# A change to a kernel

A Trainium2 kernel in Tile. Each change is traced through the code before it is run; then its result is given, and at the end why.

## The inputs

From the reference program:

~~~python
D_MODEL = 1024
BATCH = 1
SEQ = 512
DEPTH = 2
HEAD_DIM = 64
MIX_WIDTH = D_MODEL
FOX_HEADS = MIX_WIDTH // (4 * HEAD_DIM)
MOBA_HEADS = MIX_WIDTH // (4 * HEAD_DIM)
RWKV_HEADS = MIX_WIDTH // (2 * HEAD_DIM)
FOX_WIDTH = FOX_HEADS * HEAD_DIM
MOBA_WIDTH = MOBA_HEADS * HEAD_DIM
RWKV_WIDTH = RWKV_HEADS * HEAD_DIM
RWKV_DECAY_LORA = 64
RWKV_ICLR_LORA = 64
RWKV_GATE_LORA = 160
RWKV_GN_EPS = 64e-5
FOX_IN = 3 * FOX_WIDTH + FOX_HEADS
MOBA_IN = 3 * MOBA_WIDTH
RWKV_IN = 3 * RWKV_WIDTH + RWKV_DECAY_LORA + RWKV_ICLR_LORA + RWKV_GATE_LORA
IN_WIDTH = FOX_IN + MOBA_IN + RWKV_IN
FOX_QBLOCK = 128
MOBA_BLOCK = 256
MOBA_TOPK = 3
MOBA_QCHUNK = 32
ROPE_THETA = 500000.0
ROPE_DIM = HEAD_DIM // 4
FFN_DIM = 2816
MEM_LEN = 256
XATTN_HEADS = 4
XATTN_HEAD_DIM = 128
XATTN_WIDTH = XATTN_HEADS * XATTN_HEAD_DIM
NORM_EPS = 1e-6
kernel_name = 'hybrid_fox_rwkv7_moba_macaron'
~~~

The reference program's inputs, by name, type and shape:

~~~text
x: float32 [1, 512, 1024]
mem: float32 [1, 256, 1024]
positions: int32 [1, 512]
ffn1_norm: float32 [2, 1024]
ffn1_w_in: float32 [2, 1024, 5632]
ffn1_w_out: float32 [2, 2816, 1024]
mix_norm: float32 [2, 1024]
mix_w_in: float32 [2, 1024, 3364]
mix_w_out: float32 [2, 1024, 1024]
fox_f_bias: float32 [2, 4]
fox_q_gain: float32 [2, 64]
fox_k_gain: float32 [2, 64]
moba_q_gain: float32 [2, 64]
moba_k_gain: float32 [2, 64]
rwkv_mu: float32 [2, 1824]
rwkv_w0: float32 [2, 512]
rwkv_w2: float32 [2, 64, 512]
rwkv_a0: float32 [2, 512]
rwkv_a2: float32 [2, 64, 512]
rwkv_g2: float32 [2, 160, 512]
rwkv_k_k: float32 [2, 512]
rwkv_k_a: float32 [2, 512]
rwkv_r_k: float32 [2, 8, 64]
rwkv_ln_w: float32 [2, 512]
rwkv_ln_b: float32 [2, 512]
xattn_norm: float32 [2, 1024]
xattn_mem_norm: float32 [2, 1024]
xattn_w_q: float32 [2, 1024, 512]
xattn_w_kv: float32 [2, 1024, 1024]
xattn_q_gain: float32 [2, 128]
xattn_k_gain: float32 [2, 128]
xattn_w_out: float32 [2, 512, 1024]
ffn2_norm: float32 [2, 1024]
ffn2_w_in: float32 [2, 1024, 5632]
ffn2_w_out: float32 [2, 2816, 1024]
~~~

## The kernel

This version passes the check below. Parts that the changes do not touch are left out, as marked.

~~~python
import numpy as np
import concourse.bass as bass
from concourse import mybir
from concourse.masks import make_identity
F32 = mybir.dt.float32
F32R = mybir.dt.float32r
BF16 = mybir.dt.bfloat16
I32 = mybir.dt.int32
AF = mybir.ActivationFunctionType
ALU = mybir.AluOpType
AX = mybir.AxisListType
PSUM = bass.MemoryType.PSUM
P = 128
D = 1024
KC = D // P
# ... lines 16 to 21 stand in the diff
Z_LO = Z_R + 3 * 512
DECAY = float(np.exp(-0.5))
GN_EPS = 64e-5
# ... lines 25 to 39 left out
H = (slice(0, 64), slice(64, 128))
def c3(ap):
    return ap.rearrange("p (c t) -> p c t", c=8)
def f32(ap):
    return ap.bitcast(F32)
class TagPool:
    def __init__(self, pool, bufs):
        self.pool, self.bufs = pool, bufs
    def tile(self, shape, dtype, name, tag):
        return self.pool.tile(shape, dtype, name=name, tag=tag, bufs=self.bufs.get(tag, 1))
class Trunk:
    def __init__(self, tc, ins, out):
        self.tc, self.nc, self.ins, self.out = tc, tc.nc, ins, out
    def load_raw(self, src, kc, cols, dst=None, off=0):
# ... lines 54 to 58 left out
    def split(self, v, gain=None):
        nc = self.nc
        a, n = v.shape[1], v.shape[2]
        hi = self.wpool.tile([P, 1024], F32R, name="whi", tag="whi")
        lo = self.wpool.tile([P, 1024], F32R, name="wlo", tag="wlo")
# ... lines 64 to 69 left out
        mm = self.nc.tensor.matmul
        mm(ps, lh, rh, start=start, stop=False)
        mm(ps, lh, rl, start=False, stop=False)
        mm(ps, ll, rh, start=False, stop=stop)
    def setup(self, const):
        nc, ins = self.nc, self.ins
        self.ident = const.tile([P, P], F32, name="ident")
# ... lines 77 to 90 left out
    def load_params(self, pool, pspool):
        nc, ins = self.nc, self.ins
        n = self.nparam
        for l in range(DEPTH):
            st = pool.tile([P, P], F32, name="pstage", tag="pstage")
            nc.gpsimd.memset(st, 1.0)
            for name, o in self.poff.items():
                ap = ins[name][l]
                if len(ap.shape) == 2:
                    ap = ap.rearrange("a b -> (a b)")
                w = ap.shape[0]
                full = w // P
                if full:
# ... lines 104 to 109 stand in the diff
    def par(self, name, l, i=0):
        o = self.poff[name] + i
        return self.params[:, l, o:o + 1]
    def load_x(self, pool, pspool):
        nc = self.nc
        xin = self.ins['x'][0]
        toks = []
        for t in range(NT):
            xt = pool.tile([P, D], F32, name="xtok", tag="xtok")
# ... lines 119 to 123 left out
        ps = pspool.tile([P, 512], F32, name="psx", tag="st")
# ... lines 125 to 127 left out
    def norm_begin(self, name, l, pool):
        self.nrm = (name, l, pool)
        self.xh = self.xg.tile([P, KC, S], F32R, name="xh", tag="xh")
        self.xl = self.xg.tile([P, KC, S], F32R, name="xl", tag="xl")
        self.sqacc = pool.tile([P, S], F32, name="sqacc", tag="sqacc")
    def norm_chunk(self, m, pspool):
        nc = self.nc
        name, l, pool = self.nrm
        g = self.par(name, l, m)
        xm = self.x[:, m, :]
        nc.scalar.activation(self.xh[:, m, :], xm, AF.Copy, scale=g)
        nc.vector.scalar_tensor_tensor(self.xl[:, m, :], xm, g, f32(self.xh[:, m, :]), op0=ALU.mult, op1=ALU.subtract)
        if m == 0:
            nc.scalar.activation(self.sqacc, xm, AF.Square)
            return
        sq = pool.tile([P, S], F32, name="sq", tag="sq")
        nc.scalar.activation(sq, xm, AF.Square)
        if m < KC - 1:
            nc.gpsimd.tensor_tensor(self.sqacc, self.sqacc, sq, op=ALU.add)
            return
        ps = pspool.tile([P, 512], F32, name="psx", tag="st")
        for t in range(NT):
            c = slice(t * P, (t + 1) * P)
            nc.tensor.matmul(ps[:, t:t + 1], self.sqacc[:, c], self.ones[:, :1], start=True, stop=False)
            nc.tensor.matmul(ps[:, t:t + 1], sq[:, c], self.ones[:, :1], start=False, stop=True)
        ms = self.small.tile([P, NT], F32, name="ms", tag="ms")
        nc.vector.tensor_scalar(ms, ps[:, :NT], 1.0 / D, EPS, op0=ALU.mult, op1=ALU.add)
        self.rs = self.small.tile([P, NT], F32, name="rs", tag="rs")
        self.rsqrt(self.rs, ms)
        psb = pspool.tile([P, 512], F32, name="psx", tag="st")
        for t in range(NT):
            nc.tensor.transpose(psb[:, t * P:(t + 1) * P], self.rs[:, t:t + 1].to_broadcast([P, P]), self.ident)
        self.rsb = self.small.tile([P, S], F32, name="rsb", tag="rsb")
        nc.scalar.activation(self.rsb, psb, AF.Copy)
    def rsqrt(self, out, in_):
        self.nc.gpsimd.tensor_tensor(out, in_, self.mhalf.to_broadcast(list(in_.shape)), op=ALU.pow)
    def project_out(self, pspool, chunks, w, coef, after=None):
        nc = self.nc
        kc = w.shape[0] // P
        for u in range(4):
            raw = self.load_raw(w[:, u * 256:(u + 1) * 256], kc, 256)
            for j in range(2):
                m = 2 * u + j
                wh, wl = self.split(raw[:, :, j * P:(j + 1) * P])
                ps = pspool.tile([P, 512], F32, name="acc", tag="acc")
                for i, (k, h, lo) in enumerate(chunks):
                    self.three(ps, wh[:, k, :], wl[:, k, :], h, lo, i == 0, i == kc - 1)
                xm = self.x[:, m, :]
                nc.vector.scalar_tensor_tensor(xm, ps, coef, xm, op0=ALU.mult, op1=ALU.add)
                if after is not None:
                    after(m)
    def ffn(self, ap, sp, hpool, l, which, nxt):
        nc = self.nc
        w_in, w_out = self.ins[which + '_w_in'][l], self.ins[which + '_w_out'][l]
        xh, xl, rsb = self.xh, self.xl, self.rsb
        after = None
        for first, nu in ((0, 4), (4, 4), (8, 3)):
            chunks = []
            for u in range(first, first + nu):
                raws = [self.load_raw(w_in[:, o + u * 256:o + (u + 1) * 256], KC, 256) for o in (0, FF)]
                for j in range(2):
# ... lines 189 to 191 left out
                        ps = ap.tile([P, 512], F32, name="acc", tag="acc")
# ... lines 193 to 205 left out
                    chunks.append((len(chunks), th, tl))
            if first == 8:
                if nxt is None:
                    def after(m):
                        self.store_chunk(sp, hpool, m)
                else:
# ... lines 212 to 217 stand in the diff
        ps = pspool.tile([P, 512], F32, name="psx", tag="st")
        for t in range(NT):
            nc.tensor.transpose(ps[:, t * P:(t + 1) * P], self.x[:, m, t * P:(t + 1) * P], self.ident)
        o = pool.tile([P, S], F32, name="o", tag="g")
# ... lines 222 to 224 left out
    def make_masks(self, const, tmp):
# ... lines 226 to 242 left out
        t1 = tmp.tile([P, 64], F32, name="lmask1", tag="lmask1", bufs=1)
# ... lines 244 to 261 left out
        self.identb = const.tile([P, P], BF16, name="identb")
        nc.vector.tensor_copy(self.identb, self.ident)
        self.maskb = const.tile([P, P], BF16, name="maskb")
# ... lines 265 to 273 left out
        for sc in self.scP:
            self.nc.gpsimd.dma_start(sc.rearrange("h c s t -> (h c s t)").rearrange("(p n) -> p n", p=P), z)
    def derive_params(self, const):
        nc = self.nc
        d = self.dpar = const.tile([P, DEPTH, 13], F32, name="dpar")
        for l in range(DEPTH):
            for o, name in ((0, 'rwkv_w0'), (4, 'rwkv_a0')):
                nc.vector.tensor_scalar(d[:, l, o:o + 4], self.params[:, l, self.poff[name]:self.poff[name] + 4], 0.5, None,
# ... lines 282 to 289 stand in the diff
        nc.scalar.dma_start(pi, self.ins['positions'][0].rearrange("(t p) -> t p", p=P))
        pf = pool.tile([NT, P], F32, name="posf", tag="posf")
        nc.vector.tensor_copy(pf, pi)
        ps = pspool.tile([P, 512], F32, name="psx", tag="st")
        nc.tensor.transpose(ps[:, :NT], pf, self.ident[:NT, :NT])
        pos = pool.tile([P, NT], F32, name="pos", tag="pos")
# ... lines 296 to 303 left out
        src = ang
        for c in PI_PARTS:
            nc.vector.scalar_tensor_tensor(r[:, 0], k, -c, src, op0=ALU.mult, op1=ALU.add)
            src = r[:, 0]
        nc.vector.tensor_scalar(r[:, 1], r[:, 0], TWO_PI / 4, None, op0=ALU.add)
# ... lines 309 to 316 stand in the diff
            self.three(ps[:m], wh[:, k, :], wl[:, k, :], self.xh[:, k, :], self.xl[:, k, :], k == 0, k == KC - 1)
        return ps
    def shift(self, ps, m, mu, out):
        nc = self.nc
        z = self.rw.tile([P, S + 1], F32, name="zt", tag="zt")
        nc.gpsimd.memset(z[:m, 0:1], 0.0)
# ... lines 323 to 329 stand in the diff
        rawb = self.wpool.tile([P, KC * 256], F32, name="wraw", tag="wraw")[:, :KC * 36].rearrange("p (k n) -> p k n", k=KC)
        nc.sync.dma_start(rawb[:, :, 0:32], w[:, Z_LO + 256:Z_LO + 288].rearrange("(k p) n -> p k n", p=P))
        nc.sync.dma_start(rawb[:, :, 32:36], w[:, 768:772].rearrange("(k p) n -> p k n", p=P))
        self.tw = rw.tile([P, S], F32, name="tw", tag="tw")
        ps = self.zproj(ap, *self.split(raw[:, :, 0:P]), P)
        self.shift(ps, P, self.par('rwkv_mu', l, 12), self.tw)
        nc.scalar.activation(self.tw[0:64], self.tw[0:64], AF.Tanh)
        self.gs = []
        for i, m in ((0, P), (1, 32)):
            g = rw.tile([P, S], F32, name=f"gs{i}", tag=f"gs{i}")
            if i == 0:
# ... lines 341 to 352 stand in the diff
            nc.scalar.dma_start(fb[32:36, :], self.ins['fox_f_bias'][l].unsqueeze(1))
# ... lines 354 to 360 stand in the diff
        nc.vector.tensor_copy(f, pf[:, :16])
        e = rw.tile([P, 16], F32, name="fe", tag="fe")
        nc.vector.scalar_tensor_tensor(e, f, -1.0, f, op0=ALU.mult, op1=ALU.min)
        nc.scalar.activation(e, e, AF.Exp)
        q = rw.tile([P, 16], F32, name="fq", tag="fq")
# ... lines 366 to 368 left out
        t2 = rw.tile([P, 16], F32, name="ft", tag="ft")
        nc.vector.tensor_tensor(t2, e, e, op=ALU.mult)
        nc.vector.tensor_scalar(q, t2, 1.0 / 15, None, op0=ALU.mult)
        for d in (13, 11, 9, 7, 5, 3):
            nc.vector.scalar_tensor_tensor(q, q, 1.0 / d, t2, op0=ALU.add, op1=ALU.mult)
# ... lines 374 to 390 stand in the diff
        for i, nm in ((1, "k"), (0, "r"), (2, "v")):
            raw = self.load_raw(w[:, Z_R + i * 512 + hp * P:Z_R + i * 512 + hp * P + P], KC, P)
            pz = self.zproj(ap, *self.split(raw), P)
            out = rw.tile([P, S], F32, name="z" + nm, tag="z" + nm)
            self.shift(pz, P, self.par('rwkv_mu', l, 4 * i + hp), out)
            krv.append(out)
        return krv
    def rwkv_scaled(self, l, hp, krv, rp):
        nc, rw = self.nc, self.rw
        mm, tr = nc.tensor.matmul, nc.tensor.transpose
        ch = slice(hp * P, hp * P + P)
        k, r, v = krv
        st = {"v": v}
        def ps():
            return rp.tile([P, 512], F32, name="el", tag="el")
# ... lines 406 to 411 left out
        sq = e()
        nc.scalar.activation(sq, k, AF.Square, scale=kkg)
# ... lines 414 to 422 left out
        nc.scalar.activation(ld, pw, AF.Tanh, scale=0.5, bias=self.dpar[:, l, hp:hp + 1])
# ... lines 424 to 430 left out
        nc.scalar.activation(Di, L, AF.Exp, scale=-1.0)
        DC = st["DC"] = rw.tile([P, 8, 1], F32, name="DC", tag="DC")
# ... lines 433 to 436 left out
        nc.scalar.activation(a, pa, AF.Tanh, scale=0.5, bias=self.dpar[:, l, 4 + hp:5 + hp])
# ... lines 438 to 450 left out
        E = st["E"] = rw.tile([P, 8, 2, 64], F32, name="E", tag="E")
        B = st["B"] = rw.tile([P, 8, 2, 64], F32, name="B", tag="B")
# ... lines 453 to 458 left out
        R = st["R"] = rw.tile([P, 8, 64], F32, name="R", tag="R")
# ... lines 460 to 462 left out
        mm(pbn, self.blk, r, start=True, stop=True)
        nc.vector.tensor_tensor(v, v, pbn, op=ALU.mult)
        return st
    def rwkv_inverse(self, l, hp, st, rp):
        nc, rw = self.nc, self.rw
        mm, tr = nc.tensor.matmul, nc.tensor.transpose
        E, B, R, DC = st["E"], st["B"], st["R"], st["DC"]
        def ps(c=8):
            return rp.tile([P, 512], F32, name="t1", tag="t1").rearrange("p (c t) -> p c t", c=c)
# ... lines 472 to 477 left out
        scA, scP = self.scA[hp % 2], self.scP[hp % 2]
        for h in range(2):
            nc.sync.dma_start(scA[h].rearrange("c s t -> s c t"), G[H[h], h])
        A = rw.tile([64, 16, 16], F32, name="A16", tag="A16")
        for q in range(4):
# ... lines 483 to 489 stand in the diff
            nc.vector.tensor_tensor(tmp[:, 0:u, 0:n], A[:, 0:u, u:u + 1].to_broadcast([64, u, n]),
                                    I[:, u:u + 1, u:16].to_broadcast([64, u, n]), op=ALU.mult)
            nc.vector.tensor_tensor(I[:, 0:u, u:16], I[:, 0:u, u:16], tmp[:, 0:u, 0:n], op=ALU.subtract)
        for q in range(4):
            d = slice(16 * q, 16 * q + 16)
            nc.sync.dma_start(scP.rearrange("h c s t -> (h c) s t")[:, d, d], I[d])
        Pf = st["Pf"] = rw.tile([P, 8, 64], F32, name="Pf", tag="Pf")
# ... lines 497 to 499 left out
        N = st["N"] = rw.tile([P, 2, 8, 64], F32, name="N", tag="N")
# ... lines 501 to 506 left out
        nc.gpsimd.tensor_tensor(B2, B2, DC.to_broadcast([P, 8, P]), op=ALU.mult)
        BT = st["BT"] = rw.tile([P, 8, P], F32, name="BT", tag="BT")
        self.rwkv_rows(BT, B, ps)
        KV = st["KV"] = rw.tile([P, 8, P], F32, name="KV", tag="KV")
# ... lines 511 to 516 left out
        X = st["X"] = rw.tile([P, 8, 64], F32, name="X", tag="X")
        nc.scalar.activation(X, px, AF.Copy)
        def tk():
            return rw.tile([P, 8, 64], F32, name="tk1", tag="tk1")
# ... lines 521 to 547 left out
        nc.vector.tensor_tensor(Pf, Pf, p2, op=ALU.subtract)
        p4 = ps(16)
        V2 = rw.tile([P, 8, 32], F32, name="V2", tag="V2")
# ... lines 551 to 567 left out
    def rwkv_states(self, l, hp, st, rp):
        nc, rw = self.nc, self.rw
        mm, tr = nc.tensor.matmul, nc.tensor.transpose
        R, DC, N, BT, KV, X, Pf, bv = (st[n] for n in ("R", "DC", "N", "BT", "KV", "X", "Pf", "v"))
# ... lines 572 to 575 left out
        def ps(c=8):
            return rp.tile([P, 512], F32, name="t2", tag="t2").rearrange("p (c t) -> p c t", c=c)
        def tk():
            return rw.tile([P, 8, 64], F32, name="tk2", tag="tk2")
# ... lines 580 to 592 left out
        nc.gpsimd.tensor_tensor(Ac, self.id64.unsqueeze(1).to_broadcast([P, 8, 64]), DC.to_broadcast([P, 8, 64]), op=ALU.mult)
# ... lines 594 to 614 left out
        sm = rw.tile([P, 2, 2, NT], F32, name="sm", tag="sm")
# ... lines 616 to 628 left out
        nc.vector.tensor_reduce(var, y2, axis=AX.X, op=ALU.add)
        nc.vector.tensor_scalar(var, var, 1.0 / 64, GN_EPS, op0=ALU.mult, op1=ALU.add)
        self.rsqrt(var, var)
        nc.vector.tensor_tensor(yc, yc, var.unsqueeze(2).to_broadcast([P, 8, 64]), op=ALU.mult)
        pyt = ps(1)[:, 0, :]
        for t in range(NT):
            tr(pyt[:, t * P:(t + 1) * P], yc[:, 2 * t:2 * t + 2, :].rearrange("p a b -> p (a b)"), self.ident)
        out = self.yr[:, hp, :]
        nc.scalar.activation(out, pyt, AF.Identity, scale=self.par('rwkv_ln_w', l, hp), bias=self.par('rwkv_ln_b', l, hp))
        nc.gpsimd.tensor_tensor(out, out, bv, op=ALU.add)
        pgt = ps(1)[:, 0, :]
        mm(pgt, g2[:, 0, :], self.gs[0], start=True, stop=False)
        mm(pgt, g2[0:32, 1, :], self.gs[1][0:32], start=False, stop=True)
        nc.vector.tensor_tensor(out, out, pgt, op=ALU.mult)
    def ztok(self, w, col, us, ap, sink):
        for u in us:
            raw = self.load_raw(w[:, col + u * 256:col + (u + 1) * 256], KC, 256)
            parts = [self.split(raw[:, 4 * i:4 * i + 4, :]) for i in range(2)]
            pss = [ap.tile([P, 512], F32, name="acc", tag="acc") for _ in range(2)]
            for t in range(NT):
                o = pss[t // 2][:, (t % 2) * 256:(t % 2) * 256 + 256]
                for i, (wh, wl) in enumerate(parts):
                    for kk in range(4):
                        k = 4 * i + kk
                        a, b = self.xh[:, k, t * P:(t + 1) * P], self.xl[:, k, t * P:(t + 1) * P]
                        mm = self.nc.tensor.matmul
                        mm(o, a, wh[:, kk, :], start=k == 0, stop=False)
                        mm(o, b, wh[:, kk, :], start=False, stop=False)
# ... lines 657 to 689 stand in the diff
        nc.vector.tensor_reduce(mx, sp[:, :, :n], axis=AX.X, op=ALU.max)
        nc.vector.tensor_scalar(mx, mx, -scale, None, op0=ALU.mult)
        p = at.tile([P, 2, S], F32, name="p", tag="p")
        sm = at.tile([P, 2], F32, name="sm", tag="sm")
        for h in range(2):
# ... lines 695 to 755 stand in the diff
        self.rsqrt(ms, ms)
        for k in range(0, KC, 2):
            ps = bp.tile([P, 512], F32, name="acc", tag="acc")
# ... lines 759 to 761 left out
            for i in range(2):
                g = self.par('xattn_mem_norm', l, k + i)
                src = ps[:, i * 256:(i + 1) * 256]
# ... lines 765 to 767 left out
        kt = mt[:, :, 0:512]
        for u in range(4):
            raw = self.load_raw(w[:, u * 256:(u + 1) * 256], KC, 256)
            ps = bp.tile([P, 512], F32, name="acc", tag="acc")
            parts = [self.split(raw[:, 4 * i:4 * i + 4, :]) for i in range(2)]
            for t in range(2):
                for i, (wh, wl) in enumerate(parts):
                    for kk in range(4):
                        k = 4 * i + kk
                        self.three(ps[:, t * 256:(t + 1) * 256], mh[:, k, t * P:(t + 1) * P], ml[:, k, t * P:(t + 1) * P],
                                   wh[:, kk, :], wl[:, kk, :], k == 0, k == KC - 1)
            dst = kt if u < 2 else self.mv
            for t in range(2):
# ... lines 781 to 822 stand in the diff
        def sb(name, bufs=1):
# ... lines 824 to 893 stand in the diff
                                         self.ins['xattn_w_out'][l], 1.0, lambda m: self.norm_chunk(m, sp))
# ... lines 895 to 904 stand in the diff
                self.load_params(ld, ldp)
                self.make_masks(const, ld)
                self.make_scratch(ld)
                self.derive_params(const)
                self.rope_tables(const, ld, ldp)
# ... lines 910 to 913 left out
            for l in range(DEPTH):
                for which in ('ffn1', 'ffn2'):
# ... lines 916 to 918 left out
                    with tc.tile_pool(name="h", bufs=1, reuse_waits="tile") as hp_, \
                            tc.tile_pool(name="fp", bufs=6, space=PSUM, reuse_waits="tile") as fp, \
                            tc.tile_pool(name="fps", bufs=2, space=PSUM, reuse_waits="tile") as fps:
# ... lines 922 to 927 left out
    arrays, ins = {}, {}
# ... lines 929 to 931 left out
        ins[name] = nc.dram_tensor(f"in_{name}_dram", a.shape, mybir.dt.from_np(a.dtype), kind="ExternalInput").ap()
# ... lines 933 to 937 left out
~~~

## The check

Each version is built for the chip and then run in the instruction-level simulator with its race detector on. The run must end, and the outputs must be finite and agree with the reference within bounds. A version can fail by a data race, a semaphore race, a deadlock, NaN or inf, wrong values, a read of memory that it has not written, or a refusal by the build. The simulator fills memory that was never written with NaN and refuses most reads of bytes that still belong to an earlier tile. Tile gives a tile its slot at its first write; tiles of one tag take their slots in the order in which the code first writes them, while other ready work may be reordered; a deadlock over slots is found when the kernel is built.

## Change 1, to the kernel above

~~~diff
--- before.py
+++ after.py
@@ -16,6 +16,8 @@
 S = 512
 NT = S // P
 DEPTH = 2
+RW = {"e": 3, "tk1": 2, "tk2": 3, "zv": 2, "Pf": 2, "DC": 2}
+RP = {"acc": 2, "el": 1, "t1": 1, "t2": 2, "sp": 1}
 FF = 2816
 EPS = 1e-6
 Z_R = 772 + 768
@@ -104,6 +106,8 @@
                     nc.scalar.dma_start(st[o:o + full, :], ap[:full * P].rearrange("(r p) -> r p", p=P))
                 if w % P:
                     nc.scalar.dma_start(st[o + full:o + full + 1, :w % P], ap[full * P:].unsqueeze(0))
+                if w == 64:
+                    nc.scalar.dma_start(st[o:o + 1, 64:], ap.unsqueeze(0))
             ps = pspool.tile([P, 512], F32, name="psx", tag="st")
             nc.tensor.transpose(ps[:, :n], st[:n, :], self.ident[:n, :n])
             nc.vector.tensor_copy(self.params[:, l, :], ps[:, :n])
@@ -212,6 +216,8 @@
                     self.norm_begin(*nxt, hpool)
                     def after(m):
                         self.norm_chunk(m, sp)
+                        if which == 'ffn1':
+                            nc.sync.dma_start(self.scx[m], self.x[:, m, :])
             self.project_out(ap, chunks, w_out[first * 256:(first + nu) * 256, :], 0.5, after)
     def store_chunk(self, pspool, pool, m):
         nc = self.nc
@@ -282,8 +288,7 @@
                                         op0=ALU.mult)
             o = self.poff['rwkv_k_a']
             nc.vector.tensor_scalar(d[:, l, 8:12], self.params[:, l, o:o + 4], -1.0, 1.0, op0=ALU.mult, op1=ALU.add)
-            nc.vector.tensor_copy(d[:, l, 12:13], self.par('fox_q_gain', l))
-            nc.vector.tensor_scalar(d[0:64, l, 12:13], self.par('fox_q_gain', l)[0:64], 0.125, None, op0=ALU.mult)
+            nc.vector.tensor_scalar(d[:, l, 12:13], self.par('fox_q_gain', l), 0.125, None, op0=ALU.mult)
     def rope_tables(self, const, pool, pspool):
         nc = self.nc
         pi = pool.tile([NT, P], I32, name="posi", tag="posi")
@@ -309,8 +314,13 @@
         nc.vector.tensor_scalar(k, r[:, 1], TWO_PI / 2, None, op0=ALU.is_gt)
         nc.vector.scalar_tensor_tensor(r[:, 1], k, -TWO_PI, r[:, 1], op0=ALU.mult, op1=ALU.add)
         nc.vector.tensor_scalar(r, r, SAFE_PI, -SAFE_PI, op0=ALU.min, op1=ALU.max)
-        self.sc = const.tile([P, 2, NT, 8], F32, name="sc")
-        nc.scalar.activation(self.sc, r, AF.Sin)
+        sc = pool.tile([P, 2, NT, 8], F32, name="sc", tag="sc")
+        nc.scalar.activation(sc, r, AF.Sin)
+        self.sc = const.tile([P, 2, NT, 16], F32, name="sc16")
+        for i in range(2):
+            c = slice(8 * i, 8 * i + 8)
+            nc.vector.tensor_copy(self.sc[:, 0, :, c], sc[:, 1])
+            nc.vector.tensor_scalar(self.sc[:, 1, :, c], sc[:, 0], 2.0 * i - 1, None, op0=ALU.mult)
     def zproj(self, pspool, wh, wl, m):
         ps = pspool.tile([P, 512], F32, name="acc", tag="acc")
         for k in range(KC):
@@ -323,7 +333,7 @@
         nc.vector.tensor_tensor(z[:m, 1:], ps[:m], self.rsb[:m], op=ALU.mult)
         nc.gpsimd.tensor_tensor(out, z[:m, 0:S], z[:m, 1:], op=ALU.subtract)
         nc.vector.scalar_tensor_tensor(out, out, mu, z[:m, 1:], op0=ALU.mult, op1=ALU.add)
-    def rwkv_prep(self, l, ap):
+    def rwkv_prep(self, l, ap, rp, at, ab):
         nc, rw = self.nc, self.rw
         w = self.ins['mix_w_in'][l]
         raw = self.load_raw(w[:, Z_LO:Z_LO + 256], KC, 256)
@@ -341,12 +351,12 @@
                 ps = self.zproj(ap, *self.split(raw[:, :, P:2 * P]), P)
             else:
                 ps = self.zproj(ap, *self.split(rawb), 36)
-                self.fox_gates(l, ps, ap)
+                self.fox_gates(l, ps, rp, at, ab)
             self.shift(ps, m, self.par('rwkv_mu', l, 13 + i)[:m], g[:m])
             nc.scalar.activation(g[:m], g[:m], AF.Tanh, scale=0.5)
             nc.vector.tensor_scalar(g[:m], g[:m], 0.5, 0.5, op0=ALU.mult, op1=ALU.add)
             self.gs.append(g)
-    def fox_gates(self, l, ps, ap):
+    def fox_gates(self, l, ps, rp, at, ab):
         nc, rw = self.nc, self.rw
         fb = rw.tile([P, 1], F32, name="fb", tag="fb")
         with nc.allow_non_contiguous_dma(reason="four biases"):
@@ -354,7 +364,7 @@
         fz = rw.tile([P, S], F32, name="fz", tag="e")
         nc.vector.tensor_tensor(fz[32:36], ps[32:36], self.rsb[32:36], op=ALU.mult)
         nc.vector.tensor_scalar(fz[32:36], fz[32:36], fb[32:36], None, op0=ALU.add)
-        pf = ap.tile([P, 512], F32, name="acc", tag="acc")
+        pf = rp.tile([P, 512], F32, name="t1", tag="t1")
         for t in range(NT):
             nc.tensor.transpose(pf[:, t * 4:t * 4 + 4], fz[32:36, t * P:(t + 1) * P], self.ident[32:36, 32:36])
         f = rw.tile([P, 16], F32, name="f", tag="f")
@@ -374,17 +384,29 @@
         nc.vector.scalar_tensor_tensor(q, q, 1.0, e, op0=ALU.add, op1=ALU.mult)
         nc.vector.tensor_scalar(f, f, 0.0, None, op0=ALU.min)
         nc.vector.scalar_tensor_tensor(f, q, -2.0, f, op0=ALU.mult, op1=ALU.add)
-        pc = ap.tile([P, 512], F32, name="acc", tag="acc")
+        pc = rp.tile([P, 512], F32, name="t1", tag="t1")
         for t in range(NT):
             for u in range(t + 1):
                 nc.tensor.matmul(pc[:, t * 4:t * 4 + 4], self.upper if u == t else self.ones, f[:, u * 4:u * 4 + 4],
                                  start=u == 0, stop=u == t)
-        c = pc[:, :16].rearrange("p (t h) -> p t h", t=NT)
-        qk = self.fqk
-        nc.vector.tensor_copy(qk[:, :, 0:4, 64], c)
-        nc.gpsimd.memset(qk[:, :, 0:4, 65:66], 1.0)
-        nc.gpsimd.memset(qk[:, :, 4:8, 64:65], 1.0)
-        nc.vector.tensor_scalar(qk[:, :, 4:8, 65], c, -1.0, None, op0=ALU.mult)
+        cp = rw.tile([P, 3, 16], BF16, name="cp", tag="cp")
+        nc.vector.tensor_copy(f, pc[:, :16])
+        for i in range(3):
+            nc.vector.tensor_copy(cp[:, i], f)
+            if i < 2:
+                nc.vector.tensor_tensor(f, f, cp[:, i], op=ALU.subtract)
+        src = cp.rearrange("p i (t a h) -> p i t a h", t=NT, a=2)
+        for dst, o, sg in ((self.cq, 0, 1.0), (self.ck, 3, -1.0)):
+            pd = ab.tile([P, 2, 512], F32, name="sp", tag="sp")
+            for a in range(2):
+                tb = at.tile([P, NT, P], F32, name="p", tag="p" if a == 0 else "pT")
+                nc.gpsimd.memset(tb, 1.0)
+                for i in range(3):
+                    nc.vector.tensor_scalar(tb.rearrange("p t (h c) -> p t h c", h=2)[:, :, :, o + i], src[:, i, :, a, :], sg, None,
+                                            op0=ALU.mult)
+                for t in range(NT):
+                    nc.tensor.transpose(pd[:, a, t * P:(t + 1) * P], tb[:, t], self.ident)
+            nc.vector.tensor_copy(dst, pd)
     def rwkv_z(self, l, hp, ap):
         w, rw = self.ins['mix_w_in'][l], self.rw
         krv = []
@@ -483,7 +505,7 @@
             d = slice(16 * q, 16 * q + 16)
             nc.sync.dma_start(A[d], scA.rearrange("h c s t -> (h c) s t")[:, d, d])
         I = rw.tile([64, 16, 16], F32, name="P16", tag="P16")
-        tmp = rw.tile([64, 16, 16], F32, name="T16", tag="T16")
+        tmp = rw.tile([64, 16, 16], F32, name="T16", tag="V2")
         nc.vector.tensor_copy(I, self.id16[0:64])
         for u in range(15, 0, -1):
             n = 16 - u
@@ -657,33 +679,52 @@
                         mm(o, a, wl[:, kk, :], start=False, stop=k == KC - 1)
             for t in range(NT):
                 sink(t, pss[t // 2][:, (t % 2) * 256:(t % 2) * 256 + 256], u * 256, (u + 1) * 256)
-    def qkv(self, l, col, us, ap, qk, vt):
-        nc = self.nc
+    def values(self, l, col, ap, vt):
         def sink(t, ps, lo, hi):
-            i = lo // 256
-            dst = vt[:, t, :] if i == 2 else qk[:, t, 4 * i:4 * i + 4, 0:64]
-            nc.scalar.activation(dst, ps if i == 2 else ps.rearrange("p (h d) -> p h d", h=4), AF.Copy,
-                                 scale=self.rs[:, t:t + 1])
-        self.ztok(self.ins['mix_w_in'][l], col, us, ap, sink)
-    def head_rms(self, at, q3, n, d):
-        nc = self.nc
-        sq = at.tile([P, 512], F32, name="hsq", tag="hsq")
-        sq3 = sq[:, :n * d].rearrange("p (n d) -> p n d", n=n)
+            self.nc.scalar.activation(vt[:, t, :], ps, AF.Copy, scale=self.rs[:, t:t + 1])
+        self.ztok(self.ins['mix_w_in'][l], col, (2,), ap, sink)
+    def heads(self, w, col, u, ap, at, ab, dst, d, gain, pre=None):
+        nc = self.nc
+        n = NT * 256 // d
+        q = at.tile([P, NT, 256], F32, name="p", tag="p")
+        def sink(t, ps, lo, hi):
+            nc.scalar.activation(q[:, t, :], ps, AF.Copy, scale=self.rs[:, t:t + 1])
+        self.ztok(w, col, (u,), ap, sink)
+        def finish():
+            sq = at.tile([P, NT, 256], F32, name="pT", tag="pT")
+            self.head_rms(at, q.rearrange("p t (h d) -> p (t h) d", d=d), sq.rearrange("p t (h d) -> p (t h) d", d=d), n, d)
+            if pre is not None:
+                pre(q, sq)
+            ps = ab.tile([P, 2, 512], F32, name="sp", tag="sp")
+            for a in range(2):
+                for t in range(NT):
+                    nc.tensor.transpose(ps[:, a, t * P:(t + 1) * P], q[:, t, a * P:(a + 1) * P], self.ident)
+            if gain is None:
+                nc.vector.tensor_copy(dst, ps)
+            else:
+                nc.scalar.activation(dst, ps, AF.Copy, scale=gain)
+        return finish
+    def head_rms(self, at, q3, sq3, n, d):
+        nc = self.nc
         nc.gpsimd.tensor_tensor(sq3, q3, q3, op=ALU.mult)
-        r = at.tile([P, 8], F32, name="hr", tag="hr")
+        r = at.tile([P, 16], F32, name="hr", tag="hr")
         nc.vector.tensor_reduce(r[:, :n], sq3, axis=AX.X, op=ALU.add)
         nc.vector.tensor_scalar(r[:, :n], r[:, :n], 1.0 / d, EPS, op0=ALU.mult, op1=ALU.add)
         self.rsqrt(r[:, :n], r[:, :n])
         nc.vector.tensor_tensor(q3, q3, r[:, :n].unsqueeze(2).to_broadcast([P, n, d]), op=ALU.mult)
-    def rope(self, at, q, t):
-        nc = self.nc
-        x = q[:, :, 0:16].rearrange("p h (a b) -> p h a b", a=2)
-        cs = at.tile([P, 2, 8, 2, 8], F32, name="cs", tag="cs")
-        for i in range(2):
-            f = self.sc[:, 1 - i, t, :].unsqueeze(1).unsqueeze(1).to_broadcast([P, 8, 2, 8])
-            nc.vector.tensor_tensor(cs[:, i], x, f, op=ALU.mult)
-        nc.vector.tensor_tensor(x[:, :, 0, :], cs[:, 0, :, 0, :], cs[:, 1, :, 1, :], op=ALU.subtract)
-        nc.vector.tensor_tensor(x[:, :, 1, :], cs[:, 0, :, 1, :], cs[:, 1, :, 0, :], op=ALU.add)
+    def rope(self, l, i):
+        nc = self.nc
+        def pre(q, tmp):
+            nc.vector.tensor_tensor(q.rearrange("p t (h d) -> p (t h) d", d=64), q.rearrange("p t (h d) -> p (t h) d", d=64),
+                                    self.gm[:, i, :].unsqueeze(1).to_broadcast([P, 16, 64]), op=ALU.mult)
+            x = q.rearrange("p t (h d) -> p t h d", d=64)[:, :, :, 0:16]
+            m = tmp.rearrange("p t (i h d) -> p i t h d", i=4, d=16)
+            c, s = (self.sc[:, j].unsqueeze(2).to_broadcast([P, NT, 4, 16]) for j in range(2))
+            nc.vector.tensor_tensor(m[:, 0], x, c, op=ALU.mult)
+            nc.vector.tensor_tensor(m[:, 1, :, :, 0:8], x[:, :, :, 8:16], s[:, :, :, 0:8], op=ALU.mult)
+            nc.vector.tensor_tensor(m[:, 1, :, :, 8:16], x[:, :, :, 0:8], s[:, :, :, 8:16], op=ALU.mult)
+            nc.vector.tensor_tensor(x, m[:, 0], m[:, 1], op=ALU.add)
+        return pre
     def softmax_pt(self, at, bp, sp, n, scale=1.0):
         nc = self.nc
         mx = at.tile([P, 2], F32, name="mx", tag="mx")
@@ -695,61 +736,53 @@
             nc.scalar.activation(p[:, h, :n], sp[:, h, :n], AF.Exp, scale=scale, bias=mx[:, h:h + 1], accum_out=sm[:, h:h + 1])
         nc.vector.reciprocal(sm, sm)
         pT = at.tile([P, 2, S], F32, name="pT", tag="pT")
+        pt = bp.tile([P, 2, 512], F32, name="sp", tag="sp")
         for h in range(2):
             nc.vector.tensor_scalar(p[:, h, :n], p[:, h, :n], sm[:, h:h + 1], None, op0=ALU.mult)
-            pt = bp.tile([P, 512], F32, name="pt", tag="pt")
             for j in range(n // P):
-                nc.tensor.transpose(pt[:, j * P:(j + 1) * P], p[:, h, j * P:(j + 1) * P], self.ident)
+                nc.tensor.transpose(pt[:, h, j * P:(j + 1) * P], p[:, h, j * P:(j + 1) * P], self.ident)
             if h == 0:
-                nc.scalar.activation(pT[:, h, :n], pt[:, :n], AF.Copy)
+                nc.scalar.activation(pT[:, h, :n], pt[:, h, :n], AF.Copy)
             else:
-                nc.vector.tensor_copy(pT[:, h, :n], pt[:, :n])
+                nc.vector.tensor_copy(pT[:, h, :n], pt[:, h, :n])
         return pT.rearrange("p h (j q) -> p h j q", q=P)
-    def causal(self, l, at, bp, qk, vt, d, y0, prep):
+    def causal(self, at, bp, qT, kT, vt, t, pr, out, fox):
         nc = self.nc
         mm = nc.tensor.matmul
-        kT = at.tile([P, 4, S], F32, name="kT", tag="kT")
-        for t in range(NT):
-            self.head_rms(at, qk[:, t, :, 0:64], 8, 64)
-            gq, gk = prep(t)
-            qT = at.tile([P, 4, P], F32, name="qT", tag="qT")
-            for i in range(2):
-                ps = bp.tile([P, 512], F32, name="acc", tag="acc")
-                for h in range(4):
-                    nc.tensor.transpose(ps[0:d, h * P:(h + 1) * P], qk[:, t, 4 * i + h, :], self.ident)
-                src = ps[0:d].rearrange("p (h q) -> p h q", h=4)
-                if i == 0:
-                    nc.scalar.activation(qT[0:d], src, AF.Copy, scale=gq)
-                elif gk is None:
-                    nc.vector.tensor_copy(kT[0:d, :, t * P:(t + 1) * P], src)
-                else:
-                    nc.vector.tensor_scalar(kT[0:d, :, t * P:(t + 1) * P], src, gk, None, op0=ALU.mult)
-            n = (t + 1) * P
-            po = bp.tile([P, 512], F32, name="po", tag="po")
-            for pr in range(2):
-                sp = bp.tile([P, 2, 512], F32, name="sp", tag="sp")
-                for h in range(2):
-                    mm(sp[:, h, :n], qT[0:d, 2 * pr + h, :], kT[0:d, 2 * pr + h, :n], start=True, stop=False)
-                    mm(sp[:, h, t * P:n], self.identb, self.maskb, start=False, stop=True)
-                pT = self.softmax_pt(at, bp, sp, n)
-                for h in range(2):
-                    for j in range(t + 1):
-                        mm(po[64 * h:64 * h + 64, pr * P:(pr + 1) * P], vt[:, j, (2 * pr + h) * 64:(2 * pr + h + 1) * 64],
-                           pT[:, h, j, :], start=j == 0, stop=j == t)
-            src = po[:, :2 * P].rearrange("p (a q) -> p a q", a=2)
-            yh, yl = self.yh[:, y0:y0 + 2, t * P:(t + 1) * P], self.yl[:, y0:y0 + 2, t * P:(t + 1) * P]
-            nc.scalar.activation(yh, src, AF.Copy)
-            nc.vector.tensor_tensor(yl, src, f32(yh), op=ALU.subtract)
+        n = (t + 1) * P
+        tq = slice(t * P, n)
+        sp = bp.tile([P, 2, 512], F32, name="sp", tag="sp")
+        for h in range(2):
+            mm(sp[:, h, :n], qT[H[h], pr, tq], kT[H[h], pr, :n], start=True, stop=False)
+        if fox:
+            for h in range(2):
+                r = slice(64 * h, 64 * h + 6)
+                mm(sp[:, h, :n], self.cq[r, pr, tq], self.ck[r, pr, :n], start=False, stop=False)
+        for h in range(2):
+            mm(sp[:, h, tq], self.identb, self.maskb, start=False, stop=True)
+        pT = self.softmax_pt(at, bp, sp, n)
+        po = bp.tile([P, 2, 512], F32, name="sp", tag="sp")[:, 0] if bp.bufs.get("po") is None else \
+            bp.tile([P, 512], F32, name="po", tag="po")
+        for h in range(2):
+            c = slice((2 * pr + h) * 64, (2 * pr + h + 1) * 64)
+            for j in range(t + 1):
+                mm(po[H[h], :P], vt[:, j, c], pT[:, h, j, :], start=j == 0, stop=j == t)
+        out(po[:, :P])
+    def split_y(self, src, k, c):
+        nc = self.nc
+        nc.scalar.activation(self.yh[:, k, c], src, AF.Copy)
+        nc.vector.tensor_tensor(self.yl[:, k, c], src, f32(self.yh[:, k, c]), op=ALU.subtract)
     def mem_kv(self, l, kv, at, bp):
         nc = self.nc
         self.mkT = kv.tile([P, 4, 256], F32, name="mkT", tag="mkT")
         self.mv = kv.tile([P, 2, 512], F32, name="mv", tag="mv")
-        mt = at.tile([P, 2, D], F32, name="mt", tag="mt")
-        mh = at.tile([P, KC, 256], F32R, name="mh", tag="mh")
-        ml = at.tile([P, KC, 256], F32R, name="ml", tag="ml")
+        mhl = self.xg.tile([P, 2, KC, 256], F32R, name="mhl", tag="xh")
+        mh, ml = mhl[:, 0], mhl[:, 1]
+        mtk = self.xg.tile([P, 2, 2, D], F32, name="mtk", tag="xl")
+        mt = mtk[:, 0]
         ms = at.tile([P, 2], F32, name="mms", tag="mms")
         nc.scalar.dma_start(mt, self.ins['mem'][0].rearrange("(t p) d -> p t d", p=P))
-        sq = mh.rearrange("p k n -> p (k n)")[:, :D]
+        sq = mtk[:, 1, 0]
         for t in range(2):
             nc.scalar.activation(sq, mt[:, t, :], AF.Square, accum_out=ms[:, t:t + 1])
         nc.vector.tensor_scalar(ms, ms, 1.0 / D, EPS, op0=ALU.mult, op1=ALU.add)
@@ -781,42 +814,39 @@
                 nc.scalar.activation(dst[:, t, (u % 2) * 256:(u % 2) * 256 + 256], ps[:, t * 256:(t + 1) * 256], AF.Copy,
                                      scale=ms[:, t:t + 1])
         for t in range(2):
-            self.head_rms(at, kt[:, t, :].rearrange("p (h d) -> p h d", h=4), 4, P)
+            self.head_rms(at, kt[:, t, :].rearrange("p (h d) -> p h d", h=4),
+                          mtk[:, 1, 1, t * 512:(t + 1) * 512].rearrange("p (h d) -> p h d", h=4), 4, P)
             ps = bp.tile([P, 512], F32, name="acc", tag="acc")
             for h in range(4):
                 nc.tensor.transpose(ps[:, h * P:(h + 1) * P], kt[:, t, h * P:(h + 1) * P], self.ident)
             nc.vector.tensor_scalar(self.mkT[:, :, t * P:(t + 1) * P], ps.rearrange("p (h k) -> p h k", h=4),
                                     self.par('xattn_k_gain', l), None, op0=ALU.mult)
-    def xattn(self, l, xp, ap, bp):
+    def xattn(self, l, xp, bp):
         nc = self.nc
         mm = nc.tensor.matmul
-        q = xp.tile([P, NT, 512], F32, name="xq", tag="xq")
-        def sink(t, ps, lo, hi):
-            nc.scalar.activation(q[:, t, lo:hi], ps, AF.Copy, scale=self.rs[:, t:t + 1])
-        self.ztok(self.ins['xattn_w_q'][l], 0, range(2), ap, sink)
         oh = xp.tile([P, 4, S], F32R, name="oh", tag="oh")
         ol = xp.tile([P, 4, S], F32R, name="ol", tag="ol")
-        for t in range(NT):
-            self.head_rms(xp, q[:, t, :].rearrange("p (h d) -> p h d", h=4), 4, P)
-            ps = bp.tile([P, 512], F32, name="pt", tag="pt")
-            for h in range(4):
-                nc.tensor.transpose(ps[:, h * P:(h + 1) * P], q[:, t, h * P:(h + 1) * P], self.ident)
-            qT = xp.tile([P, 512], F32, name="xqT", tag="xqT")
-            nc.scalar.activation(qT, ps, AF.Copy, scale=self.par('xattn_q_gain', l))
-            po = bp.tile([P, 512], F32, name="po", tag="po")
-            for pr in range(2):
+        qTs, fin = [], []
+        for u in range(2):
+            qTs.append(xp.tile([P, 2, S], F32, name="xqT", tag="xqT"))
+            fin.append(self.heads(self.ins['xattn_w_q'][l], 0, u, bp, xp, bp, qTs[u], P, self.par('xattn_q_gain', l)))
+        for u in range(2):
+            fin[u]()
+            for t in range(NT):
+                tq = slice(t * P, (t + 1) * P)
                 sp = bp.tile([P, 2, 512], F32, name="sp", tag="sp")
                 for i in range(2):
-                    h = 2 * pr + i
-                    mm(sp[:, i, :256], qT[:, h * P:(h + 1) * P], self.mkT[:, h, :], start=True, stop=True)
+                    mm(sp[:, i, :256], qTs[u][:, i, tq], self.mkT[:, 2 * u + i, :], start=True, stop=True)
                 pT = self.softmax_pt(xp, bp, sp, 256, scale=P ** -0.5)
+                po = bp.tile([P, 512], F32, name="po", tag="po")
                 for i in range(2):
-                    h = 2 * pr + i
+                    h = 2 * u + i
                     for j in range(2):
-                        mm(po[:, h * P:(h + 1) * P], self.mv[:, j, h * P:(h + 1) * P], pT[:, i, j, :], start=j == 0, stop=j == 1)
-            src = po.rearrange("p (h q) -> p h q", h=4)
-            nc.scalar.activation(oh[:, :, t * P:(t + 1) * P], src, AF.Copy)
-            nc.vector.tensor_tensor(ol[:, :, t * P:(t + 1) * P], src, f32(oh[:, :, t * P:(t + 1) * P]), op=ALU.subtract)
+                        mm(po[:, i * P:(i + 1) * P], self.mv[:, j, h * P:(h + 1) * P], pT[:, i, j, :], start=j == 0, stop=j == 1)
+                src = po[:, :256].rearrange("p (h q) -> p h q", h=2)
+                o = oh[:, 2 * u:2 * u + 2, tq]
+                nc.scalar.activation(o, src, AF.Copy)
+                nc.vector.tensor_tensor(ol[:, 2 * u:2 * u + 2, tq], src, f32(o), op=ALU.subtract)
         return oh, ol
     def mixer_and_xattn(self, l):
         tc, nc = self.tc, self.nc
@@ -824,70 +854,96 @@
             return tc.tile_pool(name=name, bufs=bufs, reuse_waits="tile")
         def pp(name, bufs=1):
             return tc.tile_pool(name=name, bufs=bufs, space=PSUM, reuse_waits="tile")
+        xt = self.xp.tile([P, KC, S], F32, name="qkT", tag="x")
+        fq, fk, mq, mk = (xt[:, 2 * i:2 * i + 2, :] for i in range(4))
         with sb("raw") as raw:
-            self.fqk = raw.tile([P, NT, 8, 66], F32, name="fqk", tag="fqk")
-            mqk = raw.tile([P, NT, 8, 64], F32, name="mqk", tag="mqk")
             fv = raw.tile([P, NT, 256], F32, name="fv", tag="fv")
             mv = raw.tile([P, NT, 256], F32, name="mvv", tag="mvv")
-            self.yr = raw.tile([P, 4, S], F32, name="yr", tag="yr")
-            with sb("rw") as rw_, pp("zp", 2) as ap, pp("rp", 1) as rp_:
-                rp = TagPool(rp_, {"el": 1, "t1": 2, "t2": 3})
-                self.rw = TagPool(rw_, {"e": 3, "tk1": 2, "tk2": 4, "zv": 2, "Pf": 2, "DC": 2})
-                self.rwkv_prep(l, ap)
-                fox = lambda *us: self.qkv(l, 0, us, ap, self.fqk, fv)
-                moba = lambda *us: self.qkv(l, 772, us, ap, mqk, mv)
+            self.yr = raw.tile([P, 6, S], F32, name="yr", tag="yr")
+            self.cq = raw.tile([P, 2, S], BF16, name="cq", tag="cq")
+            self.ck = raw.tile([P, 2, S], BF16, name="ck", tag="ck")
+            self.gm = raw.tile([P, 2, 64], F32, name="gm", tag="gm")
+            for i, nm in enumerate(('moba_q_gain', 'moba_k_gain')):
+                nc.scalar.dma_start(self.gm[:, i, :], self.ins[nm][l].unsqueeze(0).to_broadcast([P, 64]))
+            nc.vector.tensor_scalar(self.gm[:, 0, :], self.gm[:, 0, :], 0.125, None, op0=ALU.mult)
+            with sb("rw") as rw_, pp("rp", 1) as rp_:
+                rp = TagPool(rp_, RP)
+                self.rw = at = TagPool(rw_, RW)
+                w = self.ins['mix_w_in'][l]
                 st, inv = {}, {}
-                def scaled(hp):
-                    st[hp] = self.rwkv_scaled(l, hp, self.rwkv_z(l, hp, ap), rp)
+                def scaled(hp, z=None):
+                    st[hp] = self.rwkv_scaled(l, hp, z or self.rwkv_z(l, hp, rp), rp)
                     inv[hp] = self.rwkv_inverse(l, hp, st[hp], rp)
                     next(inv[hp])
                 def rest(hp):
                     for _ in inv[hp]:
                         pass
-                fill = [lambda: fox(0, 1), lambda: (fox(2), moba(0)), lambda: moba(1, 2)]
-                scaled(0)
+                def fox(t, pr):
+                    self.causal(at, rp, fq, fk, fv, t, pr,
+                                lambda ps: nc.scalar.activation(self.yr[:, pr, t * P:(t + 1) * P], ps, AF.Copy), True)
+                z0 = self.rwkv_z(l, 0, rp)
+                self.rwkv_prep(l, rp, rp, at, rp)
+                scaled(0, z0)
+                f0 = self.heads(w, 0, 0, rp, at, rp, fq, 64, self.dpar[:, l, 12:13])
                 rest(0)
-                for hp in range(4):
-                    if hp < 3:
-                        scaled(hp + 1)
-                    self.rwkv_states(l, hp, st[hp], rp)
-                    if hp < 3:
-                        fill[hp]()
-                        rest(hp + 1)
+                f0()
+                scaled(1)
+                f0 = self.heads(w, 0, 1, rp, at, rp, fk, 64, self.par('fox_k_gain', l))
+                self.rwkv_states(l, 0, st[0], rp)
+                f0()
+                self.values(l, 0, rp, fv)
+                rest(1)
+                scaled(2)
+                fox(0, 0)
+                self.rwkv_states(l, 1, st[1], rp)
+                fox(0, 1)
+                fox(1, 0)
+                f0 = self.heads(w, 772, 0, rp, at, rp, mq, 64, None, self.rope(l, 0))
+                rest(2)
+                f0()
+                scaled(3)
+                fox(1, 1)
+                fox(2, 0)
+                self.rwkv_states(l, 2, st[2], rp)
+                f0 = self.heads(w, 772, 1, rp, at, rp, mk, 64, None, self.rope(l, 1))
+                rest(3)
+                f0()
+                self.values(l, 772, rp, mv)
+                fox(2, 1)
+                self.rwkv_states(l, 3, st[3], rp)
+                fox(3, 0)
+                fox(3, 1)
             with sb("kv") as kv:
-                with sb("yy") as yy:
+                yy_ = sb("yy")
+                yy = yy_.__enter__()
+                with pp("bp") as bp_:
                     self.yh = yy.tile([P, KC, S], F32R, name="yh", tag="yh")
                     self.yl = yy.tile([P, KC, S], F32R, name="yl", tag="yl")
-                    with tc.tile_pool(name="bp", bufs=1, space=PSUM, reuse_waits="tile") as bp_:
-                        bp = TagPool(bp_, {"acc": 2, "pt": 1, "po": 1, "sp": 2})
-                        with sb("at") as at:
-                            gm = at.tile([P, 2, 64], F32, name="gm", tag="gm")
-                            for i, nm in enumerate(('moba_q_gain', 'moba_k_gain')):
-                                nc.scalar.dma_start(gm[:, i, :], self.ins[nm][l].unsqueeze(0).to_broadcast([P, 64]))
-                            nc.vector.tensor_scalar(gm[:, 0, :], gm[:, 0, :], 0.125, None, op0=ALU.mult)
-                            self.causal(l, at, bp, self.fqk, fv, 66, 0,
-                                        lambda t: (self.dpar[0:66, l, 12:13], self.par('fox_k_gain', l)[0:66]))
-                            for j in range(4):
-                                nc.scalar.activation(self.yh[:, 2 + j, :], self.yr[:, j, :], AF.Copy)
-                                nc.gpsimd.tensor_tensor(self.yl[:, 2 + j, :], self.yr[:, j, :], f32(self.yh[:, 2 + j, :]), op=ALU.subtract)
-                            def prep(t):
-                                for i in range(2):
-                                    v = mqk[:, t, 4 * i:4 * i + 4, :]
-                                    nc.vector.tensor_tensor(v, v, gm[:, i, :].unsqueeze(1).to_broadcast([P, 4, 64]), op=ALU.mult)
-                                self.rope(at, mqk[:, t], t)
-                                return 1.0, None
-                            self.causal(l, at, bp, mqk, mv, 64, 6, prep)
-                        with sb("mem") as mp:
-                            self.mem_kv(l, kv, mp, bp)
-                    with sb("sq") as sqp, pp("wo", 4) as ap, pp("wos", 2) as sp:
-                        self.norm_begin('xattn_norm', l, sqp)
-                        self.project_out(ap, [(k, self.yh[:, k, :], self.yl[:, k, :]) for k in (2, 3, 4, 5, 0, 1, 6, 7)],
-                                         self.ins['mix_w_out'][l], 1.0, lambda m: self.norm_chunk(m, sp))
-                with sb("xp") as xp:
-                    with pp("xa", 1) as xa_, pp("xb", 1) as xb_:
-                        xa = TagPool(xa_, {"acc": 2})
-                        xb = TagPool(xb_, {"pt": 1, "po": 1, "sp": 2})
-                        oh, ol = self.xattn(l, xp, xa, xb)
+                    bp = TagPool(bp_, {"acc": 1, "po": 1, "sp": 3})
+                    with sb("at") as at_:
+                        at = TagPool(at_, {"p": 2, "pT": 2, "mx": 2, "sm": 2, "hr": 2})
+                        def step(t, pr):
+                            self.causal(at, bp, mq, mk, mv, t, pr,
+                                        lambda ps: self.split_y(ps, 6 + pr, slice(t * P, (t + 1) * P)), False)
+                        for j, k in enumerate((0, 1, 2, 3, 4, 5)):
+                            nc.scalar.activation(self.yh[:, k, :], self.yr[:, j, :], AF.Copy)
+                            nc.gpsimd.tensor_tensor(self.yl[:, k, :], self.yr[:, j, :], f32(self.yh[:, k, :]), op=ALU.subtract)
+                        for t in range(NT):
+                            for pr in range(2):
+                                step(t, pr)
+                        self.mem_kv(l, kv, at, bp)
+                with sb("sq") as sqp, pp("wo", 4) as ap, pp("wos", 2) as sp:
+                    self.x = self.xp.tile([P, KC, S], F32, name="x", tag="x")
+                    for m in range(KC):
+                        nc.sync.dma_start(self.x[:, m, :], self.scx[m])
+                    self.norm_begin('xattn_norm', l, sqp)
+                    self.project_out(ap, [(k, self.yh[:, k, :], self.yl[:, k, :]) for k in (2, 3, 4, 5, 0, 1, 6, 7)],
+                                     self.ins['mix_w_out'][l], 1.0, lambda m: self.norm_chunk(m, sp))
+                yy_.__exit__(None, None, None)
+                with sb("xa") as xa_:
+                    xp = TagPool(xa_, {"p": 3, "pT": 2, "mx": 2, "sm": 2, "hr": 2, "xqT": 2})
+                    with pp("xb", 1) as xb_:
+                        oh, ol = self.xattn(l, xp, TagPool(xb_, {"acc": 2, "po": 2, "sp": 2}))
                     with sb("sq") as sqp, pp("wo", 4) as ap, pp("wos", 2) as sp:
                         self.norm_begin('ffn2_norm', l, sqp)
                         self.project_out(ap, [(k, oh[:, k, :], ol[:, k, :]) for k in range(4)],
@@ -895,10 +951,12 @@
     def run(self):
         tc, nc = self.tc, self.nc
         with tc.tile_pool(name="const", bufs=1) as const, tc.tile_pool(name="xg", bufs=1) as self.xg, \
+                tc.tile_pool(name="xs", bufs=1) as self.xp, \
                 tc.tile_pool(name="small", bufs=1) as self.small, tc.tile_pool(name="w", bufs=1) as wp:
             self.wpool = TagPool(wp, {"wraw": 2, "whi": 3, "wlo": 3})
             self.setup(const)
-            self.x = const.tile([P, KC, S], F32, name="x")
+            self.x = self.xp.tile([P, KC, S], F32, name="x", tag="x")
+            self.scx = self.tc.dram_tile([KC, P, S], F32, name="scx")
             with tc.tile_pool(name="ld", bufs=4, reuse_waits="tile") as ld, \
                     tc.tile_pool(name="ldp", bufs=2, space=PSUM, reuse_waits="tile") as ldp:
                 toks = self.load_x(ld, ldp)
~~~

### Trace

1. Hunks in order.
- RW and RP: slot counts move to constants (t1 2 to 1, t2 3 to 2, tk2 4 to 3, new sp 1).
- load_params: a width-64 parameter is also loaded into columns 64 to 127.
- ffn: in ffn1, each x chunk is stored to scx[m].
- derive_params: dpar column 12 becomes gain times 0.125 on all partitions.
- rope_tables: self.sc becomes [P, 2, NT, 16].
- rwkv_prep, fox_gates: pf and pc move to t1; cumulative gates go as three BF16 parts into cq and ck.
- rwkv_inverse: tmp takes tag V2.
- values, heads, head_rms, rope: q in "p", scratch in "pT", transposes in PSUM "sp".
- softmax_pt: pt becomes a two-bank sp tile.
- causal: one (t, pr) step; output goes through out.
- mem_kv: temporaries in tags xh and xl.
- xattn: two halves of 256 columns.
- mixer_and_xattn: x's slot holds qkT; yr is [P, 6, S]; the order is new; x is reloaded from scx.
- run: pool xs and DRAM tile scx.

2. PSUM banks. In rp: acc 2 + el 1 + t1 1 + t2 2 + sp 1 of two banks = 8. In bp: acc 1 + po 1 + sp 3 x 2 = 8. In xb: acc 2 + po 2 + sp 2 x 2 = 8. wo and wos use 4 + 2 after bp or xb has closed. The Trainium skill gives 8 banks per partition, so all fit.

3. Gate rows. Does each K=6 operand find written rows? `tb` is set to 1.0 throughout. For cq, columns o+i = 0, 1, 2 of each 64-group take the parts and 3, 4, 5 remain 1. For ck, columns 3, 4, 5 take the negated parts and 0, 1, 2 remain 1. The product sums to c_q - c_k. `r = slice(64 * h, 64 * h + 6)` starts at 0 or 64, both legal row positions. src[:, i, :, a, :] is [P, 4, 2], as is the destination. This holds.

4. Can one sp slot in rp deadlock in causal? sp is written by matmuls and last read by the two Exp activations. pt is first written after p exists, and is last read by the pT copies. po, also sp since RP has no "po", is first written after pT. Each predecessor ends before its successor begins. In SBUF, "p" has one slot. heads(0, 0) holds it across rest(0), heads(0, 1) across states(0), and the MoBA calls across rest(2) and rest(3); no fox call lies between any heads call and its f0(). No cycle appears here.

5. V2 sharing: tmp is [64,16,16], 1,024 bytes, and V2 is [P,8,32], 1,024 bytes. tmp ends with the subtraction loop, before V2's tile call in the same generator. The next tmp comes after rest(hp). V2's last reader and the t1, t2 and tk2 users are partly in left-out lines, so the lower counts cannot be fully traced.

6. Heads and rope shapes. For d=64, n = 4 x 256 / 64 = 16, matching hr [P,16]; for d=128, n = 8. In rope, tmp splits as i=4, h=4, d=16, and m[:, 0] is [P,4,4,16] like x. Table row 1 is -sin for columns 0 to 7 and +sin for 8 to 15, giving x1 cos - x2 sin and x2 cos + x1 sin. Correct.

7. x's slot. qkT shares the single tag "x", so its first write follows the last read of x, including the scx stores. The later x tile is filled by eight DMAs, m = 0 to 7, from scx, each stored in ffn1 after its chunk was updated. No unwritten byte there.

8. mem_kv: mhl is 2 x 8 x 256 x 4 = 16,384 bytes, as xh is; mtk is 2 x 2 x 1024 x 4 = 16,384, as xl is. sq is mtk[:, 1, 0] and the head_rms scratch is mtk[:, 1, 1, ...]; neither touches mt. The layout closes.

9. yr. It now has chunks 0 to 5. Who writes each? The only printed RWKV write is in rwkv_states: `out = self.yr[:, hp, :]`, with hp = 0, 1, 2, 3. Does a hunk alter that line? The last hunk before it is -483/+505 and the next is -657/+679, both at offset 22, and the line lies between, so it stays. The Fox write is `nc.scalar.activation(self.yr[:, pr, t * P:(t + 1) * P], ps, AF.Copy)` with pr = 0, 1.
Trips: fox(0,0) writes chunk 0, columns 0 to 127; fox(1,0) chunk 0, 128 to 255; fox(3,1) chunk 1, 384 to 511. states(0) wrote chunk 0 and states(1) writes chunk 1. Written chunks are thus {0, 1, 2, 3}, with 0 and 1 shared by Fox and RWKV. Do the remaining chunks have any writer?

10. Writers of chunks 4 and 5. The left-out lines 551-567, 572-575, 594-614 and 616-628 lie mostly inside methods that use hp, but the tile's RWKV result is visibly formed after them in out. The orchestration in mixer_and_xattn is wholly printed and holds no memset or other write to yr's chunks 4 and 5. So chunks 4 and 5 have no writer.

11. Readers. `for j, k in enumerate((0, 1, 2, 3, 4, 5)):` gives j = k. The first trip reads yr[:, 0, :]; the middle trip j=3 reads chunk 3; j=4 runs `nc.scalar.activation(self.yh[:, 4, :], self.yr[:, 4, :], AF.Copy)`, 512 columns never written in this tile; j=5 repeats it, and the GpSimd subtraction reads the same bytes again. The consumer's chunk list (2, 3, 4, 5, 0, 1, 6, 7) takes RWKV in 2 to 5, so placement is wrong as well: RWKV hp = 2, 3 stand at 2, 3, hp = 0, 1 are overwritten by Fox, and 4, 5 hold nothing.

12. What do those bytes hold? In the raw pool, fv and mvv are 4,096 bytes each, and yr's chunks 4 and 5 are bytes 8,192 to 12,287 of a 12,288-byte tile. If the pool is laid in tile order, that is about 16 to 20 KiB into space that the closed ld pool and the ffn pool h used earlier. h held up to eight th, tl pairs, far more than 20 KiB at 2 KiB each. So the bytes most likely still belong to an earlier tile, which the simulator refuses; if not, they are NaN fill. The exact address is not printed.

13. Remaining places. For xattn's "p" tag, three slots serve two held q tiles plus one softmax tile, so no cycle closes. "pT" has two slots, used in turn. The SBUF total cannot be formed from the printed lines.

14. Weighing. The read of yr chunks 4 and 5 happens on every schedule in layer 0, since no instruction writes them. The overwritten RWKV chunks 0 and 1 would give wrong values, but only at the outputs, later. A slot deadlock from the lower counts is possible only through unseen lines. The forecast is a stop at a read of bytes this tile never wrote, with NaN as the lesser alternative.

Verdict before the run: it reads memory that it has not written, or goes out of bounds (chance of passing: 2 in 100).

### Result

The version read memory that it had not written, or went out of bounds.

~~~text
RuntimeError: Attempt to read data for sbuf tensor yr_2673 (id: 325) accessed memory that's potentially conflicting with
  - th_2044 (line 51, 
~~~

## Trying a fix

Steps 9 to 12 found this: `yr_2673` (id 325) is read while unwritten bytes of it still belong to `th_2044`, the ffn tile; "line 51" stands in that tile's entry, where the message is cut. RWKV needs chunks 2 to 5, as the consumer's list already has.

~~~diff
--- before.py
+++ after.py
@@ -656,5 +656,5 @@
         for t in range(NT):
             tr(pyt[:, t * P:(t + 1) * P], yc[:, 2 * t:2 * t + 2, :].rearrange("p a b -> p (a b)"), self.ident)
-        out = self.yr[:, hp, :]
+        out = self.yr[:, 2 + hp, :]
         nc.scalar.activation(out, pyt, AF.Identity, scale=self.par('rwkv_ln_w', l, hp), bias=self.par('rwkv_ln_b', l, hp))
         nc.gpsimd.tensor_tensor(out, out, bv, op=ALU.add)
~~~

Fox then writes chunks 0 and 1 and RWKV chunks 2 to 5, all 512 columns each, so every read of `yr` finds written bytes and `yh` matches the order that `project_out` expects. The tile's size and all slot counts stay as they were, and the build had already ended. The remaining risk is a later fault that this stop hid, such as a value error in the gates or in `xattn`; the printed shapes speak against it. Chance of passing: 89 in 100.

The patched version passed the check.

The pass confirms the one-index repair: the six chunks are written before the copy loop reads them, and the RWKV and Fox values stand where `project_out` takes them. It does not show a chip's behaviour, since the patched version was not run on one. The patch cures the fault, adds no ordering and keeps the whole change. No other printed place shows the same slip.

## Why change 1 failed

The rule that decides the case, that bytes of an earlier tile may not be read, is the checker's. Before the change, `yr` had four chunks, Fox did not use it, and the copy put j into `yh` chunk 2 + j. A chip would be harmed too, by the code alone: `project_out` would take stale bytes as RWKV output, and two RWKV chunks are lost. No chip run shows it.

The trace in hindsight. The forecast was right, and steps 9 to 11 decided it. Step 12's address and the owner of the bytes rested on a guess about pool layout and on left-out lines; the message settles the owner. The overlap of Fox and RWKV on chunks 0 and 1, seen in steps 9 and 11, is absent from the patched version. Steps 5 and 14 left the lower slot counts open, and step 13 the SBUF total; the patched version keeps both and passes, so the build finds no deadlock and no overflow there.

To carry over. When a tile gains chunks or another producer, list the indices each producer writes, unchanged lines included, and compare that set with the indices the consumer reads.
